# A change to a kernel

A Trainium2 kernel in Tile. Each change is traced through the code before it is run; then its result is given, and at the end why.

## The inputs

From the reference program:

~~~python
D_MODEL = 1024
BATCH = 1
SEQ = 2048
DEPTH = 1
CHUNK = 64
D_MIX = D_MODEL
D_A = D_MIX // 2
D_B = D_MIX - D_A
A_HEADS = 4
A_BLOCK = 128
A_HEAD_DIM = D_A // A_HEADS
B_HEADS = 4
B_DK = D_B // 2
B_DV = D_B
B_HEAD_K = B_DK // B_HEADS
B_HEAD_V = B_DV // B_HEADS
B_GATE_RANK = 16
B_GATE_TAU = 16.0
D_FF = 4 * D_MODEL
D_IN = 2 * D_A + 2 * B_DK + 2 * B_DV + B_GATE_RANK
EPS = 1e-6
kernel_name = "hybrid_gmlp_gla_sqrelu_sandwich"
_drawn_inputs = setup_inputs
def setup_inputs(seed: int = 0) -> dict:
    key = jax.random.key(seed)
    ks = jax.random.split(key, 20)
    n = jax.random.normal
    def gain(k, d):
        return 1.0 + 0.05 * n(k, (DEPTH, d), jnp.float32)
    return {
        "x": n(ks[0], (BATCH, SEQ, D_MODEL), jnp.float32),
        "pre_mix_g": gain(ks[1], D_MODEL),
        "w_in": n(ks[2], (DEPTH, D_MODEL, D_IN), jnp.float32) * D_MODEL ** -0.5,
        "gmlp_ln_g": gain(ks[3], D_A),
        "gmlp_ln_b": 0.02 * n(ks[4], (DEPTH, D_A), jnp.float32),
        "gmlp_ws": n(ks[5], (DEPTH, A_HEADS, A_BLOCK, A_BLOCK), jnp.float32) * A_BLOCK ** -0.5,
        "gmlp_bs": 1.0 + 0.1 * n(ks[6], (DEPTH, A_HEADS, A_BLOCK), jnp.float32),
        "gmlp_out_g": gain(ks[7], D_A),
        "gla_gate_w": n(ks[8], (DEPTH, B_GATE_RANK, B_DK), jnp.float32) * B_GATE_RANK ** -0.5,
        "gla_gate_b": 0.5 * n(ks[9], (DEPTH, B_DK), jnp.float32),
        "gla_out_g": gain(ks[10], B_DV),
        "w_out": n(ks[11], (DEPTH, D_MIX, D_MODEL), jnp.float32) * D_MIX ** -0.5,
        "post_mix_g": gain(ks[12], D_MODEL),
        "pre_ff_g": gain(ks[13], D_MODEL),
        "w_ff1": n(ks[14], (DEPTH, D_MODEL, D_FF), jnp.float32) * D_MODEL ** -0.5,
        "w_ff2": n(ks[15], (DEPTH, D_FF, D_MODEL), jnp.float32) * D_FF ** -0.5,
        "post_ff_g": gain(ks[16], D_MODEL),
    }
def setup_inputs(seed=0):
    import zlib
    import numpy as np
    out = dict(_drawn_inputs(seed))
    spreads = {}
    factors = {'gmlp_ln_g': 10.357,
     'gmlp_ln_b': 25.083,
     'gla_out_g': 2.869,
     'gmlp_bs': 3.854,
     'gmlp_out_g': 2.971}
    for name, (base, spread) in spreads.items():
        noise = np.random.default_rng([zlib.crc32(name.encode()), seed]).standard_normal(out[name].shape)
        drawn = base * np.exp(spread * noise) if base else spread * noise
        out[name] = __import__('jax').numpy.asarray(drawn.astype(out[name].dtype))
    for name, factor in factors.items():
        out[name] = (out[name] * factor).astype(out[name].dtype)
    return out
~~~

## The kernel

This version passes the check below.

~~~python
from contextlib import ExitStack
import numpy as np
import concourse.bass as bass
import concourse.tile as tile
from concourse import mybir
from concourse._compat import with_exitstack
F32 = mybir.dt.float32
F32R = mybir.dt.float32r
U32 = mybir.dt.uint32
AF = mybir.ActivationFunctionType
ALU = mybir.AluOpType
PSUM = bass.MemoryType.PSUM
DRAM = bass.MemoryType.DRAM
P = 128
D = 1024
S = 2048
KT = D // P
DFF = 4 * D
EPS = 1e-6
TB = 512
NB = S // TB
TPB = TB // P
NT = S // P
HALF = 1024
NH = S // HALF
TPH = HALF // P
FG = 4
NBIG = 40
NW = 6
NG = DFF // (P * FG)
GROUPS = {
    "vb": [(1536, 512)],
    "q": [(1024, 256), (2560, 16)],
    "k": [(1280, 256)],
    "g": [(2048, 512)],
    "v": [(512, 512)],
    "u": [(0, 512)],
}
def run_together(main, jobs, width=2, rate=1):
    active = []
    turn = 0
    for todo in main:
        for _ in range(rate if todo is None else todo):
            while len(active) < width and jobs:
                active.append(jobs.pop(0)())
            if not active:
                break
            turn %= len(active)
            if next(active[turn], "end") == "end":
                active.pop(turn)
            else:
                turn += 1
@with_exitstack
def trunk(
    ctx: ExitStack, tc, x, xt, pre_mix_g, w_in, ln_g, ln_b, wst, bst, out_g, gate_w, gate_b,
    w_out, post_mix_g, pre_ff_g, w1, w2, post_ff_g, tri, sel, mask, ident_in, out,
):
    nc = tc.nc
    v, a, pe, pool, dma = nc.vector, nc.scalar, nc.tensor, nc.gpsimd, nc.sync
    ctx.enter_context(tc.manual_schedule(engines={mybir.EngineType.PE}))
    cst = ctx.enter_context(tc.tile_pool(name="cst", bufs=1))
    big = ctx.enter_context(tc.tile_pool(name="big", bufs=NBIG))
    dram = ctx.enter_context(tc.tile_pool(name="dram", bufs=1, space=DRAM))
    ps = ctx.enter_context(tc.tile_pool(name="ps", bufs=4, space=PSUM))
    outp = ctx.enter_context(ExitStack())
    wp = outp.enter_context(tc.tile_pool(name="wp", bufs=1, reuse_waits="tile"))
    mixp = ctx.enter_context(ExitStack())
    mix = mixp.enter_context(tc.tile_pool(name="mix", bufs=1, side="right", reuse_waits="tile"))
    h_d = [dram.tile([P, D], F32, name=f"h_d{i}") for i in range(NT)]
    ht_d = [dram.tile([P, KT, TB], F32, name=f"ht_d{b}") for b in range(NB)]
    mhalf = cst.tile([P, 4], F32, name="mhalf")
    v.memset(mhalf, -0.5)
    gpre = cst.tile([P, KT], F32, name="gpre")
    dma.dma_start(gpre, pre_mix_g)
    ident = cst.tile([P, P], F32, name="ident")
    outg = cst.tile([P, KT], F32, name="outg")
    fgt = cst.tile([P, KT], F32, name="fgt")
    def slot(name, dt=F32):
        return big.tile([P, 512], dt, name=name, tag="big")
    def split_lo(out_lo, src, hi):
        v.tensor_tensor(out_lo, src, hi.bitcast(F32), ALU.subtract)
    def mm3(ps, ahi, alo, bhi, blo, start, stop):
        pe.matmul(ps, ahi, blo, start=start, stop=False)
        pe.matmul(ps, ahi, bhi, start=False, stop=False)
        pe.matmul(ps, alo, bhi, start=False, stop=stop)
    def bank(name, tag="mx"):
        return ps.tile([P, 512], F32, name=name, tag=tag)
    def rsqrt(small, ss, n, scale, name):
        r = small.tile([P, n], F32, name=f"rs_{name}", tag="rs", bufs=6)
        v.tensor_scalar(r, ss, scale, EPS, ALU.mult, ALU.add)
        pool.tensor_tensor(r, r, mhalf[:, :n], ALU.pow)
        return r
    lng = mix.tile([P, 512], F32, name="lng")
    lnb = mix.tile([P, 512], F32, name="lnb")
    gw = mix.tile([16, 256], F32, name="gw")
    gb = mix.tile([P, 256], F32, name="gb")
    wt = mix.tile([P, 512], F32, name="wt")
    bs = mix.tile([P, 4], F32, name="bs")
    msk = mix.tile([P, P], U32, name="msk")
    trif = mix.tile([P, 260], F32, name="trif")
    trir = mix.tile([P, 260], F32R, name="trir")
    stm = [mix.tile([P, 512], F32, name=f"stm{i}") for i in range(2)]
    qtm = [mix.tile([P, 512], F32, name=f"qtm{i}") for i in range(2)]
    pg = wp.tile([P, D], F32, name="pg")
    def consts():
        dma.dma_start(ident, ident_in)
        dma.dma_start(gw, gate_w)
        dma.dma_start(gb, gate_b.partition_broadcast(P))
        dma.dma_start(msk, mask)
        dma.dma_start(trif[:, 0:256], tri)
        dma.dma_start(trif[:, 256:258], sel)
        dma.dma_start(lng, ln_g.partition_broadcast(P))
        dma.dma_start(lnb, ln_b.partition_broadcast(P))
        dma.dma_start(wt, wst)
        dma.dma_start(bs, bst)
        dma.dma_start(outg, out_g)
        dma.dma_start(fgt, pre_ff_g)
        dma.dma_start(pg, post_mix_g.partition_broadcast(P))
        v.tensor_copy(trir[:, 0:258], trif[:, 0:258])
        v.memset(wt.rearrange("p (h i) -> p h i", h=4)[64:P, :, 0:64], 0.0)
        for s in stm + qtm:
            v.memset(s, 0.0)
    def stage(name):
        return wp.tile([P, 512], F32, name=name, tag="ws", bufs=4)
    def load_y(b, k):
        xs = stage(f"xt_{b}_{k}")
        dma.dma_start(xs, xt[k * P:(k + 1) * P, b * TB:(b + 1) * TB])
        hi, lo = slot(f"yh_{b}_{k}", F32R), slot(f"yl_{b}_{k}", F32R)
        a.activation(hi, xs, AF.Copy, scale=gpre[:, k:k + 1])
        v.scalar_tensor_tensor(lo, xs, gpre[:, k:k + 1], hi.bitcast(F32), ALU.mult, ALU.subtract)
        return hi, lo
    def load_w(name, src, cols, k, gain=None):
        st = stage(f"ws_{name}_{k}")
        at = 0
        for c0, c in cols:
            dma.dma_start(st[:, at:at + c], src[k * P:(k + 1) * P, c0:c0 + c])
            at += c
        hi = wp.tile([P, 512], F32R, name=f"wh_{name}_{k}", tag="wh", bufs=NW)
        lo = wp.tile([P, 512], F32R, name=f"wl_{name}_{k}", tag="wl", bufs=NW)
        hi, lo, st = hi[:, :at], lo[:, :at], st[:, :at]
        if gain is None:
            a.copy(hi, st)
            split_lo(lo, st, hi)
        else:
            a.activation(hi, st, AF.Copy, scale=gain)
            v.scalar_tensor_tensor(lo, st, gain, hi.bitcast(F32), ALU.mult, ALU.subtract)
        return hi, lo
    def product(name, ks, lhs, rhs, evac, todo=None):
        pss = None
        for k in ks:
            wh, wl = rhs(k)
            lh = [lhs(k, t) for t in range(TPB)]
            if pss is None:
                pss = [bank(f"pp_{name}_{t}", "mm") for t in range(TPB)]
            for t in range(TPB):
                mm3(pss[t][:, :wh.shape[-1]], *lh[t], wh, wl, k == ks[0], k == ks[-1])
            if k == ks[-1]:
                for t in range(TPB):
                    evac(t, pss[t][:, :wh.shape[-1]])
            yield todo
    def stats_x(b):
        ss = mix.tile([P, TPB], F32, name=f"ssx{b}", tag="ssx", bufs=2)
        for t in range(TPB):
            xr = wp.tile([P, D], F32, name=f"xr_{b}_{t}", tag="xr", bufs=2)
            i = b * TPB + t
            dma.dma_start(xr, x[i * P:(i + 1) * P, :])
            a.activation(xr, xr, AF.Square, accum_out=ss[:, t:t + 1])
        r = mix.tile([P, TPB], F32, name=f"rx{b}", tag="rx", bufs=2)
        v.tensor_scalar(r, ss, 1.0 / D, EPS, ALU.mult, ALU.add)
        pool.tensor_tensor(r, r, mhalf[:, :TPB], ALU.pow)
        return r
    z = {}
    ab = {}
    state = None
    def put(i, src, part):
        pt = bank(f"pt{i}_{part}")
        for k in range(4):
            pe.transpose(pt[:, k * P:(k + 1) * P], src[:, k * P:(k + 1) * P], ident)
        hi, lo = slot(f"abh{i}_{part}", F32R), slot(f"abl{i}_{part}", F32R)
        a.copy(hi, pt)
        split_lo(lo, pt, hi)
        ab[i, part] = (hi, lo)
    def gla(i):
        nonlocal state
        qlr, kk, vb, sg = z.pop(("q", i)), z.pop(("k", i)), z.pop(("vb", i)), z.pop(("g", i))
        p0 = bank(f"lt{i}")
        pe.transpose(p0[0:16, 0:P], qlr[:, 256:272], ident)
        lrt = mix.tile([16, P], F32, name=f"lrt{i}", tag="lrt", bufs=2)
        v.tensor_copy(lrt, p0[0:16, 0:P])
        yield
        p1 = bank(f"gt{i}")
        pe.matmul(p1[:, 0:256], lrt, gw, start=True, stop=True)
        xs = mix.tile([P, 256], F32, name=f"xs{i}", tag="xs", bufs=2)
        v.tensor_tensor(xs, p1[:, 0:256], gb, ALU.add)
        e = mix.tile([P, 256], F32, name=f"e{i}", tag="e", bufs=2)
        a.activation(e, xs, AF.Abs)
        a.activation(e, e, AF.Exp, scale=-1.0)
        a.activation(e, e, AF.Ln, bias=1.0)
        v.scalar_tensor_tensor(xs, xs, 0.0, e, ALU.min, ALU.subtract)
        lah = mix.tile([P, 256], F32R, name=f"lah{i}", tag="lah", bufs=2)
        lal = mix.tile([P, 256], F32R, name=f"lal{i}", tag="lal", bufs=2)
        v.tensor_copy(lah, xs)
        split_lo(lal, xs, lah)
        yield
        p2 = bank(f"cm{i}")
        for n, m in ((0, 0), (256, P)):
            pe.matmul(p2[:, n:n + 256], trir[:, m:m + P], lal, start=True, stop=False)
            pe.matmul(p2[:, n:n + 256], trir[:, m:m + P], lah, start=False, stop=True)
        p3 = bank(f"dc{i}")
        for hf in range(2):
            sl = slice(hf * P, (hf + 1) * P)
            pe.matmul(p3[:, 2 * hf:2 * hf + 2], lal[:, sl], trir[:, 256:258], start=True, stop=False)
            pe.matmul(p3[:, 2 * hf:2 * hf + 2], lah[:, sl], trir[:, 256:258], start=False, stop=True)
        e1 = mix.tile([P, 256], F32, name=f"e1_{i}", tag="e1", bufs=1)
        e2 = mix.tile([P, 256], F32, name=f"e2_{i}", tag="e2", bufs=1)
        e3 = mix.tile([P, 256], F32, name=f"e3_{i}", tag="e3", bufs=1)
        dec = mix.tile([P, 4], F32, name=f"dec{i}", tag="dec", bufs=3)
        a.activation(e1, p2[:, 0:256], AF.Exp)
        a.activation(e2, p2[:, 0:256], AF.Exp, scale=-1.0)
        a.activation(e3, p2[:, 256:512], AF.Exp)
        a.activation(dec, p3[:, 0:4], AF.Exp)
        qe = mix.tile([P, 256], F32, name=f"qe{i}", tag="qe", bufs=2)
        ke = mix.tile([P, 256], F32, name=f"ke{i}", tag="ke", bufs=2)
        kd = mix.tile([P, 256], F32, name=f"kd{i}", tag="kd", bufs=2)
        v.scalar_tensor_tensor(qe, qlr[:, 0:256], 0.125, e1, ALU.mult, ALU.mult)
        v.tensor_tensor(ke, kk, e2, ALU.mult)
        pool.tensor_tensor(kd, kk, e3, ALU.mult)
        yield
        p4 = bank(f"qk{i}")
        for n in range(2):
            pe.transpose(p4[:, n * P:(n + 1) * P], qe[:, n * P:(n + 1) * P], ident)
            pe.transpose(p4[:, 256 + n * P:256 + (n + 1) * P], ke[:, n * P:(n + 1) * P], ident)
        kt = mix.tile([P, 256], F32, name=f"kt{i}", tag="kt", bufs=2)
        a.copy(kt, p4[:, 256:512])
        qt = qtm[i % 2]
        qv = qt.rearrange("p (f h i) -> p f h i", f=2, h=2)
        pv = p4[:, 0:256].rearrange("p (f i) -> p f i", f=2)
        a.copy(qv[0:64, :, 0, :], pv[0:64])
        v.tensor_copy(qv[64:P, :, 1, :], pv[64:P])
        yield
        p5 = bank(f"sc{i}")
        for hf in range(2):
            sl = slice(hf * 256, (hf + 1) * 256)
            pe.matmul(p5[:, sl], kt[:, hf * P:(hf + 1) * P], qt[:, sl], start=True, stop=True)
        sm = stm[i % 2]
        v.copy_predicated(
            sm.rearrange("p (h i) -> p h i", h=4), msk.unsqueeze(1).broadcast_to([P, 4, P]),
            p5.rearrange("p (h i) -> p h i", h=4),
        )
        before = state
        if before is not None:
            sp = mix.tile([P, 256], F32, name=f"sp{i}", tag="sp", bufs=2)
            for hf in range(2):
                v.tensor_scalar(sp[:, hf * P:(hf + 1) * P], before[:, hf * P:(hf + 1) * P],
                                dec[:, 2 * hf:2 * hf + 1], None, ALU.mult)
        if i < NT - 1:
            p7 = bank(f"up{i}")
            for h in range(4):
                p0h, hf = (h % 2) * 64, h // 2
                pe.matmul(p7[p0h:p0h + 64, hf * P:(hf + 1) * P], kd[:, h * 64:(h + 1) * 64],
                          vb[:, h * P:(h + 1) * P], start=True, stop=True)
            state = mix.tile([P, 256], F32, name=f"st{i}", tag="st", bufs=2)
            for hf in range(2):
                sl = slice(hf * P, (hf + 1) * P)
                if before is None:
                    v.tensor_copy(state[:, sl], p7[:, sl])
                else:
                    v.scalar_tensor_tensor(state[:, sl], before[:, sl], dec[:, 2 * hf + 1:2 * hf + 2],
                                           p7[:, sl], ALU.mult, ALU.add)
        yield
        p6 = bank(f"o{i}")
        for h in range(4):
            hs, hf = slice(h * P, (h + 1) * P), h // 2
            pe.matmul(p6[:, hs], sm[:, hs], vb[:, hs], start=True, stop=before is None)
            if before is not None:
                pe.matmul(p6[:, hs], qt[:, hs], sp[:, hf * P:(hf + 1) * P], start=False, stop=True)
        ss = mix.tile([P, 4], F32, name=f"sso{i}", tag="sso", bufs=2)
        for h in range(4):
            a.activation(jk(i, h), p6[:, h * P:(h + 1) * P], AF.Square,
                         accum_out=ss[:, h:h + 1])
        r = rsqrt(mix, ss, 4, 1.0 / P, f"o{i}")
        for h in range(4):
            hs = slice(h * P, (h + 1) * P)
            v.scalar_tensor_tensor(sg[:, hs], p6[:, hs], r[:, h:h + 1], sg[:, hs], ALU.mult, ALU.mult)
        yield
        put(i, sg, 1)
    def jk(i, h):
        return mix.tile([P, P], F32, name=f"jo{i}_{h}", tag="jo", bufs=1)
    def gmlp(i):
        u, vv = z.pop(("u", i)), z.pop(("v", i))
        st = mix.tile([P, 6], F32, name=f"bn{i}", tag="bn", bufs=2)
        v.bn_stats(st, vv)
        mv = mix.tile([P, 2], F32, name=f"mv{i}", tag="mv", bufs=2)
        v.bn_aggr(mv, st)
        r = rsqrt(mix, mv[:, 1:2], 1, 1.0, f"v{i}")
        v.scalar_tensor_tensor(vv, vv, mv[:, 0:1], lng, ALU.subtract, ALU.mult)
        v.scalar_tensor_tensor(vv, vv, r, lnb, ALU.mult, ALU.add)
        yield
        p0 = bank(f"mixd{i}")
        for h in range(4):
            hs = slice(h * P, (h + 1) * P)
            pe.matmul(p0[:, hs], wt[:, hs], vv[:, hs], start=True, stop=True)
        for h in range(4):
            hs = slice(h * P, (h + 1) * P)
            v.scalar_tensor_tensor(u[:, hs], p0[:, hs], bs[:, h:h + 1], u[:, hs], ALU.add, ALU.mult)
        ss = mix.tile([P, 1], F32, name=f"ssa{i}", tag="ssa", bufs=2)
        a.activation(vv, u, AF.Square, accum_out=ss)
        r = rsqrt(mix, ss, 1, 1.0 / 512, f"a{i}")
        v.tensor_scalar(u, u, r, None, ALU.mult)
        yield
        put(i, u, 0)
    mm_out = {}
    def out_evac(b, hf):
        def go(t, pst):
            i = b * TPB + t
            if hf == 0:
                h = wp.tile([P, D], F32, name=f"h{i}", tag="h", bufs=4)
                ss = wp.tile([P, 2], F32, name=f"ssm{i}", tag="ssm", bufs=5)
                mm_out[i] = (h, ss)
            h, ss = mm_out[i]
            cs = slice(hf * 512, (hf + 1) * 512)
            a.activation(h[:, cs], pst, AF.Square, accum_out=ss[:, hf:hf + 1])
            v.tensor_tensor(h[:, cs], pst, pg[:, cs], ALU.mult)
        return go
    def hpost(i):
        b, t = i // TPB, i % TPB
        h, ss = mm_out.pop(i)
        xr = wp.tile([P, D], F32, name=f"xq{i}", tag="xr", bufs=2)
        dma.dma_start(xr, x[i * P:(i + 1) * P, :])
        v.tensor_tensor(ss[:, 0:1], ss[:, 0:1], ss[:, 1:2], ALU.add)
        r = rsqrt(wp, ss[:, 0:1], 1, 1.0 / D, f"m{i}")
        v.scalar_tensor_tensor(h, h, r, xr, ALU.mult, ALU.add)
        dma.dma_start(h_d[i], h)
        a.activation(xr, h, AF.Square, accum_out=ss[:, 1:2])
        r = rsqrt(wp, ss[:, 1:2], 1, 1.0 / D, f"h{i}")
        a.activation(xr, h, AF.Copy, scale=r)
        yield
        for hf in range(2):
            pt = bank(f"ht{i}_{hf}")
            for k in range(4):
                c = hf * 512 + k * P
                pe.transpose(pt[:, k * P:(k + 1) * P], xr[:, c:c + P], ident)
            hs = wp.tile([P, 512], F32, name=f"hts{i}_{hf}", tag="hts", bufs=2)
            v.tensor_tensor(
                hs.rearrange("p (k t) -> p k t", k=4), pt.rearrange("p (k t) -> p k t", k=4),
                fgt[:, hf * 4:hf * 4 + 4].unsqueeze(2).broadcast_to([P, 4, P]), ALU.mult,
            )
            dma.dma_start(ht_d[b][:, hf * 4:hf * 4 + 4, t * P:(t + 1) * P],
                          hs.rearrange("p (k t) -> p k t", k=4))
            if hf == 0:
                yield
    def row(t):
        return slice(t * P, (t + 1) * P)
    def out_proj(b, todo=None):
        for hf in range(2):
            yield from product(
                f"o{b}_{hf}", [4, 5, 6, 7, 0, 1, 2, 3],
                lambda k, t: tuple(z_[:, row(k % 4)] for z_ in ab[b * TPB + t, k // 4]),
                lambda k: load_w(f"o{b}_{hf}", w_out, [(hf * 512, 512)], k, outg[:, k:k + 1]),
                out_evac(b, hf), todo,
            )
    jobs = []
    def stream():
        for b in range(NB):
            ys = {}
            rx = None
            def y(k, t, b=b, ys=ys):
                if k not in ys:
                    ys[k] = load_y(b, k)
                return tuple(z_[:, row(t)] for z_ in ys[k])
            def keep(key, func):
                def go(t, pst):
                    i = b * TPB + t
                    if key in "qk":
                        zt = mix.tile([P, pst.shape[-1]], F32, name=f"z{key}_{i}", tag=f"z{key}", bufs=4)
                    else:
                        zt = slot(f"z{key}_{i}")
                    if func is None:
                        v.tensor_scalar(zt, pst, rx[:, t:t + 1], None, ALU.mult)
                    else:
                        a.activation(zt, pst, func, scale=rx[:, t:t + 1])
                    z[key, i] = zt
                return go
            def group(g, func):
                return product(f"{b}_{g}", range(KT), y,
                               lambda k: load_w(f"{b}_{g}", w_in, GROUPS[g], k), keep(g, func))
            def first():
                nonlocal rx
                if b > 0:
                    rx = stats_x(b)
                for k, todo in enumerate(group("g", AF.Silu)):
                    yield todo
                    if b == 0 and k == KT - 2:
                        rx = stats_x(b)
            yield from first()
            if b == 0:
                consts()
            yield from group("vb", AF.Copy)
            yield from group("q", None)
            yield from group("k", None)
            jobs.extend([lambda i=b * TPB + t: gla(i) for t in range(TPB)])
            if b > 0:
                yield from out_proj(b - 1)
                after = [lambda i=(b - 1) * TPB + t: hpost(i) for t in range(TPB)]
                if b < NB - 1:
                    jobs.extend(after)
            yield from group("v", AF.Gelu_apprx_tanh)
            yield from group("u", AF.Gelu_apprx_tanh)
            new = [lambda i=b * TPB + t: gmlp(i) for t in range(TPB)]
            jobs.extend(new)
            if b == NB - 1:
                jobs.extend(after)
        yield from out_proj(NB - 1, 4)
        yield 99
    run_together(stream(), jobs)
    mixp.close()
    outp_jobs = [lambda i=(NB - 1) * TPB + t: hpost(i) for t in range(TPB)]
    for j in outp_jobs:
        for _ in j():
            pass
    outp.close()
    f = ctx.enter_context(tc.tile_pool(name="f", bufs=1, side="right", reuse_waits="tile"))
    f2 = ctx.enter_context(tc.tile_pool(name="f2", bufs=1, reuse_waits="tile"))
    pfg = f2.tile([P, D], F32, name="pfg")
    dma.dma_start(pfg, post_ff_g.partition_broadcast(P))
    for half in range(NH):
        ht = {}
        def load_ht(j, k):
            st = slot(f"hs{half}_{j}_{k}")
            dma.dma_start(st, ht_d[half * 2 + j][:, k, :])
            hi, lo = slot(f"hth{half}_{j}_{k}", F32R), slot(f"htl{half}_{j}_{k}", F32R)
            a.copy(hi, st)
            split_lo(lo, st, hi)
            ht[j, k] = (hi, lo)
        acc = [None] * TPH
        for g in range(NG):
            fs, w2s = [], []
            for n in range(FG):
                c = g * FG + n
                st = f.tile([P, D], F32, name=f"w1s{half}_{c}", tag="stage", bufs=2)
                dma.dma_start(st, w1[c])
                w1h = f.tile([P, D], F32R, name=f"w1h{half}_{c}", tag="w1h", bufs=2)
                w1l = f.tile([P, D], F32R, name=f"w1l{half}_{c}", tag="w1l", bufs=2)
                a.copy(w1h, st)
                split_lo(w1l, st, w1h)
                fh = f.tile([P, HALF], F32R, name=f"fh{half}_{c}", tag="fh", bufs=FG)
                fl = f.tile([P, HALF], F32R, name=f"fl{half}_{c}", tag="fl", bufs=FG)
                for j in range(2):
                    pf = bank(f"pf{half}_{c}_{j}", "mm")
                    for k in range(KT):
                        if (j, k) not in ht:
                            load_ht(j, k)
                        sl = slice(k * P, (k + 1) * P)
                        mm3(pf, w1h[:, sl], w1l[:, sl], *ht[j, k], k == 0, k == KT - 1)
                    rl = slot(f"rl{half}_{c}_{j}")
                    js = slice(j * TB, (j + 1) * TB)
                    a.activation(rl, pf, AF.Relu)
                    a.activation(fh[:, js], rl, AF.Square)
                    v.scalar_tensor_tensor(rl, pf, 0.0, rl, ALU.max, ALU.mult)
                    split_lo(fl[:, js], rl, fh[:, js])
                fs.append((fh, fl))
            for n in range(FG):
                c = g * FG + n
                st = f.tile([P, D], F32, name=f"w2s{half}_{c}", tag="stage", bufs=2)
                dma.dma_start(st, w2[c * P:(c + 1) * P, :])
                w2h = f2.tile([P, D], F32R, name=f"w2h{half}_{c}", tag="w2h", bufs=FG)
                w2l = f2.tile([P, D], F32R, name=f"w2l{half}_{c}", tag="w2l", bufs=FG)
                a.copy(w2h, st)
                split_lo(w2l, st, w2h)
                w2s.append((w2h, w2l))
            for t in range(TPH):
                i = half * TPH + t
                last = g == NG - 1
                if g == 0:
                    acc[t] = f2.tile([P, D], F32, name=f"acc{half}_{t}", tag="acc", bufs=TPH)
                if last:
                    hr = [slot(f"hr{i}_{hf}") for hf in range(2)]
                    for hf in range(2):
                        dma.dma_start(hr[hf], h_d[i][:, hf * 512:(hf + 1) * 512])
                    ss = f2.tile([P, 2], F32, name=f"ssf{i}", tag="ssf", bufs=2)
                for hf in range(2):
                    cs = slice(hf * 512, (hf + 1) * 512)
                    po = bank(f"po{half}_{g}_{t}_{hf}")
                    for n in range(FG):
                        mm3(po, fs[n][0][:, row(t)], fs[n][1][:, row(t)], w2s[n][0][:, cs], w2s[n][1][:, cs],
                            n == 0, n == FG - 1)
                    if g == 0:
                        a.copy(acc[t][:, cs], po)
                    else:
                        v.tensor_tensor(acc[t][:, cs], acc[t][:, cs], po, ALU.add)
                    if last:
                        jf = slot(f"jf{i}_{hf}")
                        a.activation(jf, acc[t][:, cs], AF.Square, accum_out=ss[:, hf:hf + 1])
                        v.tensor_tensor(acc[t][:, cs], acc[t][:, cs], pfg[:, cs], ALU.mult)
                if last:
                    v.tensor_tensor(ss[:, 0:1], ss[:, 0:1], ss[:, 1:2], ALU.add)
                    r = rsqrt(f2, ss[:, 0:1], 1, 1.0 / D, f"f{i}")
                    for hf in range(2):
                        cs = slice(hf * 512, (hf + 1) * 512)
                        v.scalar_tensor_tensor(hr[hf], acc[t][:, cs], r, hr[hf], ALU.mult, ALU.add)
                        dma.dma_start(out[i * P:(i + 1) * P, cs], hr[hf])
def _constants():
    tau = 16.0
    j, i = np.arange(P)[:, None], np.arange(P)[None, :]
    mid = 64
    tri = np.zeros((P, 256), np.float32)
    tri[:, :P] = np.where((i >= mid) & (j >= mid) & (j <= i), 1 / tau, 0) - np.where(
        (i < mid) & (j > i) & (j < mid), 1 / tau, 0
    )
    tri[:, P:] = np.where(j > i, 1 / tau, 0)
    sel = np.zeros((P, 2), np.float32)
    sel[:mid, 0] = 1 / tau
    sel[:, 1] = 1 / tau
    mask = (j <= i).astype(np.uint32)
    return tri, sel, mask, np.eye(P, dtype=np.float32)
def kernel(x, pre_mix_g, w_in, gmlp_ln_g, gmlp_ln_b, gmlp_ws, gmlp_bs, gmlp_out_g, gla_gate_w, gla_gate_b,
           gla_out_g, w_out, post_mix_g, pre_ff_g, w_ff1, w_ff2, post_ff_g):
    import concourse.bacc as bacc
    from concourse.bass_utils import run_bass_kernel_spmd
    def c(z):
        return np.ascontiguousarray(z)
    x2 = c(np.asarray(x)[0])
    tri, sel, mask, ident = _constants()
    ins = {
        "x": x2,
        "xt": c(x2.T),
        "pre_mix_g": c(np.asarray(pre_mix_g)[0].reshape(KT, P).T),
        "w_in": c(np.asarray(w_in)[0]),
        "ln_g": c(np.asarray(gmlp_ln_g)[0]),
        "ln_b": c(np.asarray(gmlp_ln_b)[0]),
        "wst": c(np.asarray(gmlp_ws)[0].transpose(2, 0, 1).reshape(P, 512)),
        "bst": c(np.asarray(gmlp_bs)[0].T),
        "out_g": c(np.concatenate([np.asarray(gmlp_out_g)[0], np.asarray(gla_out_g)[0]]).reshape(KT, P).T),
        "gate_w": c(np.asarray(gla_gate_w)[0]),
        "gate_b": c(np.asarray(gla_gate_b)[0]),
        "w_out": c(np.asarray(w_out)[0]),
        "post_mix_g": c(np.asarray(post_mix_g)[0]),
        "pre_ff_g": c(np.asarray(pre_ff_g)[0].reshape(KT, P).T),
        "w1": c(np.asarray(w_ff1)[0].reshape(KT, P, DFF // P, P).transpose(2, 1, 0, 3).reshape(DFF // P, P, D)),
        "w2": c(np.asarray(w_ff2)[0]),
        "post_ff_g": c(np.asarray(post_ff_g)[0]),
        "tri": tri,
        "sel": sel,
        "mask": mask,
        "ident": ident,
    }
    nc = bacc.Bacc("TRN2", target_bir_lowering=False, num_devices=1)
    aps = [nc.dram_tensor(f"in_{n}", z.shape, mybir.dt.from_np(z.dtype), kind="ExternalInput").ap()
           for n, z in ins.items()]
    out = nc.dram_tensor("out_0", (S, D), F32, kind="ExternalOutput").ap()
    with tile.TileContext(nc) as tc:
        trunk(tc, *aps, out)
    r = run_bass_kernel_spmd(nc, [{f"in_{n}": z for n, z in ins.items()}], core_ids=[0])
    return r.results[0]["out_0"].reshape(1, S, D)
~~~

## The check

Each version is built for the chip and then run in the instruction-level simulator with its race detector on. The run must end, and the outputs must be finite and agree with the reference within bounds. A version can fail by a data race, a semaphore race, a deadlock, NaN or inf, wrong values, a read of memory that it has not written, or a refusal by the build. The simulator fills memory that was never written with NaN and refuses most reads of bytes that still belong to an earlier tile. Tile gives a tile its slot at its first write; tiles of one tag take their slots in the order in which the code first writes them, while other ready work may be reordered; a deadlock over slots is found when the kernel is built.

## Change 1, to the kernel above

~~~diff
--- before.py
+++ after.py
@@ -25,7 +25,7 @@
 NH = S // HALF
 TPH = HALF // P
 FG = 4
-NBIG = 40
+NBIG = 36
 NW = 6
 NG = DFF // (P * FG)
 GROUPS = {
@@ -36,20 +36,38 @@
     "v": [(512, 512)],
     "u": [(0, 512)],
 }
-def run_together(main, jobs, width=2, rate=1):
-    active = []
-    turn = 0
-    for todo in main:
-        for _ in range(rate if todo is None else todo):
-            while len(active) < width and jobs:
-                active.append(jobs.pop(0)())
-            if not active:
+class Jobs:
+    def __init__(self):
+        self.queue = []
+        self.active = []
+        self.now = 0
+    def add(self, *jobs):
+        self.queue.extend(jobs)
+    def step(self):
+        for j, (fn, most) in enumerate(self.queue):
+            if len(self.active) >= 4:
                 break
-            turn %= len(active)
-            if next(active[turn], "end") == "end":
-                active.pop(turn)
-            else:
-                turn += 1
+            if sum(x[0] == most for x in self.active) < most:
+                self.active.append([most, fn(), 0])
+                self.queue.pop(j)
+                break
+        for x in self.active:
+            if x[2] <= self.now:
+                wait = next(x[1], None)
+                if wait is None:
+                    self.active.remove(x)
+                else:
+                    x[2] = self.now + wait
+                return True
+        return False
+    def tick(self, steps=1):
+        self.now += 1
+        for _ in range(steps):
+            self.step()
+    def drain(self):
+        while self.queue or self.active:
+            if not self.step():
+                self.now += 1
 @with_exitstack
 def trunk(
     ctx: ExitStack, tc, x, xt, pre_mix_g, w_in, ln_g, ln_b, wst, bst, out_g, gate_w, gate_b,
@@ -59,7 +77,7 @@
     v, a, pe, pool, dma = nc.vector, nc.scalar, nc.tensor, nc.gpsimd, nc.sync
     ctx.enter_context(tc.manual_schedule(engines={mybir.EngineType.PE}))
     cst = ctx.enter_context(tc.tile_pool(name="cst", bufs=1))
-    big = ctx.enter_context(tc.tile_pool(name="big", bufs=NBIG))
+    big = ctx.enter_context(tc.tile_pool(name="big", bufs=1))
     dram = ctx.enter_context(tc.tile_pool(name="dram", bufs=1, space=DRAM))
     ps = ctx.enter_context(tc.tile_pool(name="ps", bufs=4, space=PSUM))
     outp = ctx.enter_context(ExitStack())
@@ -75,8 +93,8 @@
     ident = cst.tile([P, P], F32, name="ident")
     outg = cst.tile([P, KT], F32, name="outg")
     fgt = cst.tile([P, KT], F32, name="fgt")
-    def slot(name, dt=F32):
-        return big.tile([P, 512], dt, name=name, tag="big")
+    def slot(name, dt=F32, tag="big"):
+        return big.tile([P, 512], dt, name=name, tag=tag, bufs=4 if tag == "four" else NBIG)
     def split_lo(out_lo, src, hi):
         v.tensor_tensor(out_lo, src, hi.bitcast(F32), ALU.subtract)
     def mm3(ps, ahi, alo, bhi, blo, start, stop):
@@ -145,9 +163,11 @@
             a.activation(hi, st, AF.Copy, scale=gain)
             v.scalar_tensor_tensor(lo, st, gain, hi.bitcast(F32), ALU.mult, ALU.subtract)
         return hi, lo
-    def product(name, ks, lhs, rhs, evac, todo=None):
+    def product(name, ks, lhs, rhs, evac, steps=1, before_k=None):
         pss = None
         for k in ks:
+            if before_k and k in before_k:
+                before_k[k]()
             wh, wl = rhs(k)
             lh = [lhs(k, t) for t in range(TPB)]
             if pss is None:
@@ -157,11 +177,11 @@
             if k == ks[-1]:
                 for t in range(TPB):
                     evac(t, pss[t][:, :wh.shape[-1]])
-            yield todo
+            jobs.tick(steps)
     def stats_x(b):
         ss = mix.tile([P, TPB], F32, name=f"ssx{b}", tag="ssx", bufs=2)
         for t in range(TPB):
-            xr = wp.tile([P, D], F32, name=f"xr_{b}_{t}", tag="xr", bufs=2)
+            xr = wp.tile([P, D], F32, name=f"xr_{b}_{t}", tag="xr", bufs=3)
             i = b * TPB + t
             dma.dma_start(xr, x[i * P:(i + 1) * P, :])
             a.activation(xr, xr, AF.Square, accum_out=ss[:, t:t + 1])
@@ -169,6 +189,7 @@
         v.tensor_scalar(r, ss, 1.0 / D, EPS, ALU.mult, ALU.add)
         pool.tensor_tensor(r, r, mhalf[:, :TPB], ALU.pow)
         return r
+    jobs = Jobs()
     z = {}
     ab = {}
     state = None
@@ -187,7 +208,7 @@
         pe.transpose(p0[0:16, 0:P], qlr[:, 256:272], ident)
         lrt = mix.tile([16, P], F32, name=f"lrt{i}", tag="lrt", bufs=2)
         v.tensor_copy(lrt, p0[0:16, 0:P])
-        yield
+        yield 1
         p1 = bank(f"gt{i}")
         pe.matmul(p1[:, 0:256], lrt, gw, start=True, stop=True)
         xs = mix.tile([P, 256], F32, name=f"xs{i}", tag="xs", bufs=2)
@@ -201,7 +222,7 @@
         lal = mix.tile([P, 256], F32R, name=f"lal{i}", tag="lal", bufs=2)
         v.tensor_copy(lah, xs)
         split_lo(lal, xs, lah)
-        yield
+        yield 3
         p2 = bank(f"cm{i}")
         for n, m in ((0, 0), (256, P)):
             pe.matmul(p2[:, n:n + 256], trir[:, m:m + P], lal, start=True, stop=False)
@@ -225,7 +246,7 @@
         v.scalar_tensor_tensor(qe, qlr[:, 0:256], 0.125, e1, ALU.mult, ALU.mult)
         v.tensor_tensor(ke, kk, e2, ALU.mult)
         pool.tensor_tensor(kd, kk, e3, ALU.mult)
-        yield
+        yield 2
         p4 = bank(f"qk{i}")
         for n in range(2):
             pe.transpose(p4[:, n * P:(n + 1) * P], qe[:, n * P:(n + 1) * P], ident)
@@ -237,7 +258,7 @@
         pv = p4[:, 0:256].rearrange("p (f i) -> p f i", f=2)
         a.copy(qv[0:64, :, 0, :], pv[0:64])
         v.tensor_copy(qv[64:P, :, 1, :], pv[64:P])
-        yield
+        yield 1
         p5 = bank(f"sc{i}")
         for hf in range(2):
             sl = slice(hf * 256, (hf + 1) * 256)
@@ -267,7 +288,7 @@
                 else:
                     v.scalar_tensor_tensor(state[:, sl], before[:, sl], dec[:, 2 * hf + 1:2 * hf + 2],
                                            p7[:, sl], ALU.mult, ALU.add)
-        yield
+        yield 2
         p6 = bank(f"o{i}")
         for h in range(4):
             hs, hf = slice(h * P, (h + 1) * P), h // 2
@@ -282,7 +303,7 @@
         for h in range(4):
             hs = slice(h * P, (h + 1) * P)
             v.scalar_tensor_tensor(sg[:, hs], p6[:, hs], r[:, h:h + 1], sg[:, hs], ALU.mult, ALU.mult)
-        yield
+        yield 2
         put(i, sg, 1)
     def jk(i, h):
         return mix.tile([P, P], F32, name=f"jo{i}_{h}", tag="jo", bufs=1)
@@ -295,7 +316,7 @@
         r = rsqrt(mix, mv[:, 1:2], 1, 1.0, f"v{i}")
         v.scalar_tensor_tensor(vv, vv, mv[:, 0:1], lng, ALU.subtract, ALU.mult)
         v.scalar_tensor_tensor(vv, vv, r, lnb, ALU.mult, ALU.add)
-        yield
+        yield 2
         p0 = bank(f"mixd{i}")
         for h in range(4):
             hs = slice(h * P, (h + 1) * P)
@@ -307,8 +328,12 @@
         a.activation(vv, u, AF.Square, accum_out=ss)
         r = rsqrt(mix, ss, 1, 1.0 / 512, f"a{i}")
         v.tensor_scalar(u, u, r, None, ALU.mult)
-        yield
+        yield 2
         put(i, u, 0)
+    def finish(b, part):
+        while any((i, part) not in ab for i in range(b * TPB, (b + 1) * TPB)):
+            if not jobs.step():
+                jobs.now += 1
     mm_out = {}
     def out_evac(b, hf):
         def go(t, pst):
@@ -325,7 +350,7 @@
     def hpost(i):
         b, t = i // TPB, i % TPB
         h, ss = mm_out.pop(i)
-        xr = wp.tile([P, D], F32, name=f"xq{i}", tag="xr", bufs=2)
+        xr = wp.tile([P, D], F32, name=f"xq{i}", tag="xr", bufs=3)
         dma.dma_start(xr, x[i * P:(i + 1) * P, :])
         v.tensor_tensor(ss[:, 0:1], ss[:, 0:1], ss[:, 1:2], ALU.add)
         r = rsqrt(wp, ss[:, 0:1], 1, 1.0 / D, f"m{i}")
@@ -334,7 +359,7 @@
         a.activation(xr, h, AF.Square, accum_out=ss[:, 1:2])
         r = rsqrt(wp, ss[:, 1:2], 1, 1.0 / D, f"h{i}")
         a.activation(xr, h, AF.Copy, scale=r)
-        yield
+        yield 3
         for hf in range(2):
             pt = bank(f"ht{i}_{hf}")
             for k in range(4):
@@ -348,81 +373,63 @@
             dma.dma_start(ht_d[b][:, hf * 4:hf * 4 + 4, t * P:(t + 1) * P],
                           hs.rearrange("p (k t) -> p k t", k=4))
             if hf == 0:
-                yield
+                yield 1
     def row(t):
         return slice(t * P, (t + 1) * P)
-    def out_proj(b, todo=None):
+    def out_proj(b, steps=2):
         for hf in range(2):
-            yield from product(
+            product(
                 f"o{b}_{hf}", [4, 5, 6, 7, 0, 1, 2, 3],
                 lambda k, t: tuple(z_[:, row(k % 4)] for z_ in ab[b * TPB + t, k // 4]),
                 lambda k: load_w(f"o{b}_{hf}", w_out, [(hf * 512, 512)], k, outg[:, k:k + 1]),
-                out_evac(b, hf), todo,
+                out_evac(b, hf), steps, {0: lambda: finish(b, 0)},
             )
-    jobs = []
-    def stream():
-        for b in range(NB):
-            ys = {}
-            rx = None
-            def y(k, t, b=b, ys=ys):
-                if k not in ys:
-                    ys[k] = load_y(b, k)
-                return tuple(z_[:, row(t)] for z_ in ys[k])
-            def keep(key, func):
-                def go(t, pst):
-                    i = b * TPB + t
-                    if key in "qk":
-                        zt = mix.tile([P, pst.shape[-1]], F32, name=f"z{key}_{i}", tag=f"z{key}", bufs=4)
-                    else:
-                        zt = slot(f"z{key}_{i}")
-                    if func is None:
-                        v.tensor_scalar(zt, pst, rx[:, t:t + 1], None, ALU.mult)
-                    else:
-                        a.activation(zt, pst, func, scale=rx[:, t:t + 1])
-                    z[key, i] = zt
-                return go
-            def group(g, func):
-                return product(f"{b}_{g}", range(KT), y,
-                               lambda k: load_w(f"{b}_{g}", w_in, GROUPS[g], k), keep(g, func))
-            def first():
-                nonlocal rx
-                if b > 0:
-                    rx = stats_x(b)
-                for k, todo in enumerate(group("g", AF.Silu)):
-                    yield todo
-                    if b == 0 and k == KT - 2:
-                        rx = stats_x(b)
-            yield from first()
-            if b == 0:
-                consts()
-            yield from group("vb", AF.Copy)
-            yield from group("q", None)
-            yield from group("k", None)
-            jobs.extend([lambda i=b * TPB + t: gla(i) for t in range(TPB)])
-            if b > 0:
-                yield from out_proj(b - 1)
-                after = [lambda i=(b - 1) * TPB + t: hpost(i) for t in range(TPB)]
-                if b < NB - 1:
-                    jobs.extend(after)
-            yield from group("v", AF.Gelu_apprx_tanh)
-            yield from group("u", AF.Gelu_apprx_tanh)
-            new = [lambda i=b * TPB + t: gmlp(i) for t in range(TPB)]
-            jobs.extend(new)
-            if b == NB - 1:
-                jobs.extend(after)
-        yield from out_proj(NB - 1, 4)
-        yield 99
-    run_together(stream(), jobs)
+    for b in range(NB):
+        ys = {}
+        def y(k, t):
+            if k not in ys:
+                ys[k] = load_y(b, k)
+            return tuple(z_[:, row(t)] for z_ in ys[k])
+        def keep(key, func):
+            def go(t, pst):
+                i = b * TPB + t
+                if key in "qk":
+                    zt = mix.tile([P, pst.shape[-1]], F32, name=f"z{key}_{i}", tag=f"z{key}", bufs=4)
+                else:
+                    zt = slot(f"z{key}_{i}", tag="four" if key == "g" else "big")
+                if func is None:
+                    v.tensor_scalar(zt, pst, rx[:, t:t + 1], None, ALU.mult)
+                else:
+                    a.activation(zt, pst, func, scale=rx[:, t:t + 1])
+                z[key, i] = zt
+            return go
+        def group(g, func):
+            product(f"{b}_{g}", range(KT), y, lambda k: load_w(f"{b}_{g}", w_in, GROUPS[g], k), keep(g, func), 2,
+                    {KT - 1: lambda: finish(b - 1, 1)} if g == "g" and b > 0 else None)
+        tiles = range(b * TPB, (b + 1) * TPB)
+        rx = stats_x(b)
+        if b == 0:
+            group("g", AF.Silu)
+            consts()
+        group("vb", AF.Copy)
+        group("q", None)
+        group("k", None)
+        if b > 0:
+            group("g", AF.Silu)
+        jobs.add(*((lambda i=i: gla(i), 2) for i in tiles))
+        if b > 0:
+            out_proj(b - 1)
+            post = [(lambda i=i - TPB: hpost(i), 3) for i in tiles]
+            if b < NB - 1:
+                jobs.add(*post)
+        group("v", AF.Gelu_apprx_tanh)
+        group("u", AF.Gelu_apprx_tanh)
+        jobs.add(*((lambda i=i: gmlp(i), 4) for i in tiles))
+    jobs.add(*post)
+    out_proj(NB - 1, 4)
     mixp.close()
-    outp_jobs = [lambda i=(NB - 1) * TPB + t: hpost(i) for t in range(TPB)]
-    for j in outp_jobs:
-        for _ in j():
-            pass
-    outp.close()
+    jobs.add(*((lambda i=i: hpost(i), 3) for i in tiles))
     f = ctx.enter_context(tc.tile_pool(name="f", bufs=1, side="right", reuse_waits="tile"))
-    f2 = ctx.enter_context(tc.tile_pool(name="f2", bufs=1, reuse_waits="tile"))
-    pfg = f2.tile([P, D], F32, name="pfg")
-    dma.dma_start(pfg, post_ff_g.partition_broadcast(P))
     for half in range(NH):
         ht = {}
         def load_ht(j, k):
@@ -458,7 +465,14 @@
                     a.activation(fh[:, js], rl, AF.Square)
                     v.scalar_tensor_tensor(rl, pf, 0.0, rl, ALU.max, ALU.mult)
                     split_lo(fl[:, js], rl, fh[:, js])
+                    jobs.tick(2)
                 fs.append((fh, fl))
+            if half == 0 and g == 0:
+                jobs.drain()
+                outp.close()
+                f2 = ctx.enter_context(tc.tile_pool(name="f2", bufs=1, reuse_waits="tile"))
+                pfg = f2.tile([P, D], F32, name="pfg")
+                dma.dma_start(pfg, post_ff_g.partition_broadcast(P))
             for n in range(FG):
                 c = g * FG + n
                 st = f.tile([P, D], F32, name=f"w2s{half}_{c}", tag="stage", bufs=2)
@@ -474,7 +488,7 @@
                 if g == 0:
                     acc[t] = f2.tile([P, D], F32, name=f"acc{half}_{t}", tag="acc", bufs=TPH)
                 if last:
-                    hr = [slot(f"hr{i}_{hf}") for hf in range(2)]
+                    hr = [slot(f"hr{i}_{hf}", tag="four") for hf in range(2)]
                     for hf in range(2):
                         dma.dma_start(hr[hf], h_d[i][:, hf * 512:(hf + 1) * 512])
                     ss = f2.tile([P, 2], F32, name=f"ssf{i}", tag="ssf", bufs=2)
~~~

### Trace

1. The hunks in order.
   - `NBIG` goes from 40 to 36, and `run_together` becomes `Jobs` with per-kind limits, delays and a cap of 4 active.
   - Tag `"four"` (4 slots of 2 KiB) takes `zg` and `hr`.
   - `product` becomes a plain function with `steps` and `before_k`.
   - Tag `xr` goes from 2 to 3 buffers.
   - The yields in `gla`, `gmlp` and `hpost` carry delays, and `finish(b, part)` is new.
   - For b > 0 group g moves behind k.
   - `hpost` of block 2 is queued just before `out_proj(NB - 1, 4)`; that of block 3 runs inside the first FF group.
   - `f` opens while `wp` is open, and `f2` opens after `jobs.drain()`.

2. Space, with `wp` and `f` open together, in bytes.
   - `big` 36 × 2048 + 4 × 2048 = 81920.
   - `wp`: ws 8192, wh and wl 24576, pg 4096, xr 12288, h 16384, hts 4096, plus ssm 40 and rs 24 = 69696.
   - `f`: stage 8192, w1h and w1l 16384, fh and fl 32768 = 57344.
   - `cst`: 16 + 32 + 512 + 32 + 32 = 624.
   - The total is 209584. The Trainium skill's SBUF page gives about 208 KiB usable, so about 3,200 remain, enough for rounding of the few small tiles. The `mix` pool sums to about 51 KiB, below `f`. Space closes.

3. Does `big` run out at 36? PE order is fixed by `manual_schedule(engines={mybir.EngineType.PE})`, so a slot may not wait on PE readers that stand behind the waiting PE work. Before `out_proj(b - 1)` the live tiles are y 16, vb 4 and ab 16, exactly 36. The first `gla` pair runs at ticks 1, 2, 5, 7, 8, 10 and 12. Its `put` at tick 12 follows iteration 12, which is hf=1, k=7, the last read of the eight part-1 tiles. So slots are free in time. In `put` the source's transposes precede the new `hi`, so nothing extra is held. In the FF, ht takes 32 and leaves 4 for one load stage, `rl` and `jf`. This closes.

4. Is `ab[..., 1]` present when `out_proj` starts at k=4? For blocks 0 to 2, `finish(b - 1, 1)` runs at k=7 of the next group g. For block 3, the second `gla` pair starts at tick 13 and ends at tick 24 of the 32 across `out_proj(2)`, v and u. The key exists. The same `finish` ends the readers of the previous `zg` before the "four" slots are rewritten.

5. Can `state` be read out of order? `step` scans `active` from the front, at most two `gla` run, and both carry the same delays. The earlier one reaches its fifth segment first. A third starts only after one ends, so `qtm[i % 2]` is also free.

6. Does `stats_x` meet paused `hpost` jobs holding all three `xr` slots? In block 1, H0 and H1 are started at tick 17, run at 18, 21 and 23; H2 and H3 run at 25, 28 and 29. Block 2 starts after tick 32, so none is paused. Block 3 repeats this. It closes.

7. Tag `h` has `bufs=4`, and `out_evac` for hf=0 writes four new ones. Are the previous four read by then in the last `out_proj(NB - 1, 4)`? The queue holds G12..G15 (limit 4), then H8..H11 (limit 3). With `now` counted from zero:
   - Iteration 1, now=1: four steps start and run G12..G15, next due at 3.
   - now=2: nothing. now=3: all four run segment 2, due at 5. now=4: nothing.
   - Iteration 5 (k=0): `finish(3, 0)` finds nothing ready, sets now=5, then runs four puts. The second, third and fourth steps start H8, H9 and H10 without running them, since the G jobs stand earlier in the list.
   - Tick of iteration 5, now=6: H8, H9 and H10 run segment 1, and `yield 3` makes them due at 9. H11 cannot start: three jobs of limit 3 are active.
   - now=7 and now=8: nothing.
   - Iteration 8 (k=3): `evac` runs before `jobs.tick`. It creates h12..h15. h8, h9 and h10 have had their last read; h11 has not.

8. Could the scheduler move H11's read earlier? That read is not PE work, so its code position alone is harmless. H11's first segment writes `xq11` with tag `xr`, `bufs=3`. Its slots are held by xq8, xq9 and xq10. Each is read by `pe.transpose(pt[...], xr[:, c:c + P], ident)` for both hf values, with `yield 1` between them. The tick of iteration 8, now=9, issues only the hf=0 transposes. The hf=1 transposes, which end xq8, come at now=10, after the matmuls of `o3_1` iteration 1.

9. What must those matmuls have? `pss` for `o3_1` takes four banks of tag "mm", `bufs=4`, in order t=0..3. The t=3 bank needs the t=3 bank of `o3_0` evacuated. That evacuation begins `a.activation(h[:, cs], pst, AF.Square, ...)` into h15. Slots are given at first write: h12, h13 and h14 take those of h8, h9 and h10, and h15 needs h11's.
   - The cycle is: the t=3 matmul of `o3_1` waits for the bank, the bank for h15, h15 for h11, h11 for H11's segment 1, that for an `xr` slot, and the slot for the hf=1 transposes of H8, H9 or H10.
   - Those transposes stand behind the t=3 matmul in fixed PE order. No other `xr` slot exists and no other reader order is open. The suspicion holds.

10. Does the old code show the same? It ran jobs without delays, four resumes per iteration and 28 before that evacuation, against 24 needed for four `gmlp` and four `hpost`. The delay of 3 makes the difference.

11. The rest, briefly: `outp.close()` comes after `jobs.drain()`, and `f2` opens only then. `ht_d` blocks 0 and 1 are written before `load_ht` of half 0, and blocks 2 and 3 before half 1. The lambdas bind `i` by default argument. New operands are the same kinds on the same engines.

12. Forecast: the slot cycle over h11, `xr` and the "mm" bank is fixed by the job schedule and PE order, independent of timing, and is found when the kernel is built. No race or space fault was found ahead of it. A deadlock is expected first.

Verdict before the run: it deadlocks (chance of passing: 6 in 100).

### Result

The version deadlocked.

~~~text
DeadlockException: Deadlock detected!
Tile xq11_7728 (needed by I-7729, InstDMACopy from kernel.py::354) is waiting for a slot of tag 'xr' of pool 'wp' (bufs=3); all of that tag's slots are held by xq10_7575, xq8_7549, xq9_7562.
Tile hr2_0_12151 (needed by I-12153, InstDMACopy from kernel.py::493) is waiting for a slot of tag 'four' of pool 'big' (bufs=4); all of that tag's slots are held by hr0_0_12057, hr0_1_12058, hr1_0_12104, hr1_1_12105.
Tile h15_7654 (needed by I-7656, InstActivation from kernel.py::347) is waiting for a slot of tag 'h' of pool 'wp' (bufs=4); all of that tag's slots are held by h11_6563, h12_7642, h13_7646, h14_7650.
Tile w2s0_0_8385 (needed by I-8386, InstDMACopy from kernel.py::479) is waiting for a slot of tag 'stage' of pool 'f' (bufs=2); all of that tag's slots are held by w1s0_2_8182, w1s0_3_8287.
Tile wh_o3_1_2_7849 (needed by I-7851, InstActivation from kernel.py::163) is waiting for a slot of tag 'wh' of pool 'wp' (bufs=6); all of that tag's slots are held by wh_o3_1_0_7805, wh_o3_1_1_7831, wh_o3_1_4_7684, wh_o3_1_5_7743, wh_o3_1_6_7761, wh_o3_1_7_7779.
Tile w1h0_2_8184 (needed by I-8186, InstTensorCopy from kernel.py::451) is waiting for a slot of tag 'w1h' of pool 'f' (bufs=2); all of that tag's slots are held by w1h0_0_7897, w1h0_1_8100.
Tile pp_o3_1_3_7691 (needed by I-7701, InstMatmult from kernel.py::101) is waiting for a slot of tag 'mm' of pool 'ps' (bufs=4); all of that tag's slots are held by pp_o3_0_3_7332, pp_o3_1_0_7688, pp_o3_1_1_7689, pp_o3_1_2_7690.
If the tiles on a line above must be live at the same time, raise bufs= for their tag or give some of them another tag.
  line 565, in kernel: with tile.TileContext(nc) as tc:
~~~

## Trying a fix

Steps 7 to 9 found this cycle: h15 waits for h11, whose reader needs xq11; xq8, xq9 and xq10 hold tag xr, and pp_o3_0_3 stays held. The hpost jobs of block 2 must issue every first segment before iteration 8 evacuates; another h buffer exceeds the about 3,200 spare bytes.

~~~diff
--- before.py
+++ after.py
@@ -377,4 +377,8 @@
     def row(t):
         return slice(t * P, (t + 1) * P)
+    def release_h(b):
+        while any(i in mm_out for i in range(b * TPB, (b + 1) * TPB)):
+            if not jobs.step():
+                jobs.now += 1
     def out_proj(b, steps=2):
         for hf in range(2):
@@ -383,5 +387,5 @@
                 lambda k, t: tuple(z_[:, row(k % 4)] for z_ in ab[b * TPB + t, k // 4]),
                 lambda k: load_w(f"o{b}_{hf}", w_out, [(hf * 512, 512)], k, outg[:, k:k + 1]),
-                out_evac(b, hf), steps, {0: lambda: finish(b, 0)},
+                out_evac(b, hf), steps, {0: lambda: finish(b, 0), 3: lambda: release_h(b - 1)},
             )
     for b in range(NB):
~~~

Before iteration 8, the loop issues both transpose halves of H8, H9 and H10, then H11's first segment, whose xr slot no longer depends on later PE work. The last reads of h8 to h11 then precede the writes of h12 to h15. Earlier blocks find mm_out already cleared, and no bytes are added. H11 finishes during o3_1. The remaining risk is a fault in the FF overlap or pool handover that this deadlock hid. Chance of passing: 84 in 100.

The patched version passed the check.

The run confirms that the cycle is gone and that no other fault showed in the check; the patched version was not run on a chip. The patch cures the fault and gives up part of H8 to H10's `yield 3` and `yield 1` spacing. "must issue every first segment before iteration 8 evacuates" is too strict: by step 8, it suffices that the last hf=1 transpose of H8, H9 or H10 precedes the first t=3 matmul of `o3_1`.

## Why change 1 failed

The deciding rule is in the check's text: a tile gets its slot at its first write, and tiles of one tag are first written in code order. With PE order fixed by `manual_schedule`, a PE instruction may not wait for a slot that only later PE work can free. Before the change, four resumes per iteration gave 28 before the evacuation in iteration 8 of the last `out_proj`, while four `gmlp` and four `hpost` jobs need 24.

On a chip. The build stops while the instructions are being ordered, so no program exists and nothing reaches a chip.

The trace in hindsight. Step 9 decided it, and the message bears it out. Step 7's count, that H11 cannot start while three jobs of limit 3 are active, recounts correctly, as do 28 and 24 in step 10. The space total of step 2 recounts to 209584; the patched version adds no tile and its build passed.

To carry over. When a change delays or limits interleaved jobs whose PE work is in fixed order, check at each evacuation that the job which last reads the slot being reused can get every slot it needs without PE work that stands behind the matmuls waiting for that evacuation.
